# A change to a kernel

A Trainium2 kernel in Tile. Each change is traced through the code before it is run; then its result is given, and at the end why.

## The inputs

From the reference program:

~~~python
D_MODEL = 1024
BATCH = 1
SEQ = 256
DEPTH = 2
EPS = 1e-6
NEG_BIG = -1e30
CONV_A_WIDTH = D_MODEL
CONV_A_K = 3
ATTN_HEADS = 16
HEAD_DIM = 64
ATTN_WIDTH = ATTN_HEADS * HEAD_DIM
ROT_DIM = HEAD_DIM // 4
ROPE_THETA = 500000.0
DILATED_PATTERNS = ((128, 1), (512, 4), (2048, 16))
Q_BLOCK = 128
SSD_EXPAND = 2
SSD_WIDTH = SSD_EXPAND * D_MODEL
SSD_HEAD_DIM = 64
SSD_HEADS = SSD_WIDTH // SSD_HEAD_DIM
SSD_GROUPS = 4
SSD_STATE = 128
SSD_CONV_K = 5
SSD_CHUNK = 128
SSD_CONV_DIM = SSD_WIDTH + 2 * SSD_GROUPS * SSD_STATE
N_BRANCH = 3
D_FF = 4 * D_MODEL
IN_SIZES = (3 * CONV_A_WIDTH, 3 * ATTN_WIDTH, SSD_WIDTH, SSD_CONV_DIM, 2 * SSD_HEADS, N_BRANCH * D_MODEL)
D_IN_PROJ = 3 * CONV_A_WIDTH + 3 * ATTN_WIDTH + SSD_WIDTH + SSD_CONV_DIM + 2 * SSD_HEADS + N_BRANCH * D_MODEL
kernel_name = "hybrid_conv_dilattn_ssd_encoder"
_drawn_inputs = setup_inputs
def setup_inputs(seed: int = 0) -> dict:
    key = jax.random.key(seed)
    ks = jax.random.split(key, 20)
    f32 = jnp.float32
    nrm = lambda k, shape, scale: jax.random.normal(k, shape, f32) * scale
    x = jax.random.normal(ks[0], (BATCH, SEQ, D_MODEL), f32)
    offsets = jax.random.randint(ks[1], (BATCH, 1), 0, 1024, dtype=jnp.int32)
    positions = offsets + jnp.arange(SEQ, dtype=jnp.int32)[None, :]
    dt_init = jnp.exp(jax.random.uniform(ks[9], (DEPTH, 2, SSD_HEADS), f32, math.log(1e-3), math.log(1e-1)))
    return {
        "x": x,
        "positions": positions,
        "mix_norm_w": 1.0 + nrm(ks[2], (DEPTH, D_MODEL), 0.02),
        "w_in": nrm(ks[3], (DEPTH, D_MODEL, D_IN_PROJ), D_MODEL ** -0.5),
        "conv_a_w": nrm(ks[4], (DEPTH, CONV_A_K, CONV_A_WIDTH), CONV_A_K ** -0.5),
        "w_a_out": nrm(ks[5], (DEPTH, CONV_A_WIDTH, D_MODEL), CONV_A_WIDTH ** -0.5),
        "w_b_out": nrm(ks[6], (DEPTH, ATTN_WIDTH, D_MODEL), ATTN_WIDTH ** -0.5),
        "ssd_conv_w": nrm(ks[7], (DEPTH, SSD_CONV_K, SSD_CONV_DIM), SSD_CONV_K ** -0.5),
        "ssd_conv_b": nrm(ks[8], (DEPTH, SSD_CONV_DIM), 0.02),
        "ssd_a_log": jnp.log(jax.random.uniform(ks[10], (DEPTH, 2, SSD_HEADS), f32, 1.0, 16.0)),
        "ssd_dt_bias": dt_init + jnp.log(-jnp.expm1(-dt_init)),
        "ssd_d": 1.0 + nrm(ks[11], (DEPTH, SSD_HEADS), 0.02),
        "ssd_norm_w": 1.0 + nrm(ks[12], (DEPTH, SSD_WIDTH), 0.02),
        "w_c_out": nrm(ks[13], (DEPTH, SSD_WIDTH, D_MODEL), SSD_WIDTH ** -0.5),
        "w_o": nrm(ks[14], (DEPTH, D_MODEL, D_MODEL), D_MODEL ** -0.5),
        "mlp_norm_w": 1.0 + nrm(ks[15], (DEPTH, D_MODEL), 0.02),
        "w_ff1": nrm(ks[16], (DEPTH, D_MODEL, D_FF), D_MODEL ** -0.5),
        "w_ff2": nrm(ks[17], (DEPTH, D_FF, D_MODEL), D_FF ** -0.5),
        "final_norm_w": 1.0 + nrm(ks[18], (D_MODEL,), 0.02),
    }
def setup_inputs(seed=0):
    import zlib
    import numpy as np
    out = dict(_drawn_inputs(seed))
    spreads = {}
    factors = {'ssd_conv_b': 3.032, 'ssd_d': 8.0, 'ssd_norm_w': 4.662, 'final_norm_w': 2.91}
    for name, (base, spread) in spreads.items():
        noise = np.random.default_rng([zlib.crc32(name.encode()), seed]).standard_normal(out[name].shape)
        drawn = base * np.exp(spread * noise) if base else spread * noise
        out[name] = __import__('jax').numpy.asarray(drawn.astype(out[name].dtype))
    for name, factor in factors.items():
        out[name] = (out[name] * factor).astype(out[name].dtype)
    return out
~~~

## The kernel

This version passes the check below.

~~~python
import heapq
import math
from contextlib import ExitStack
import numpy as np
import concourse.bass as bass
import concourse.tile as tile
from concourse import mybir
from concourse._compat import with_exitstack
F32 = mybir.dt.float32
F32R = mybir.dt.float32r
I32 = mybir.dt.int32
AF = mybir.ActivationFunctionType
ALU = mybir.AluOpType
PSUM = bass.MemoryType.PSUM
P = 128
D = 1024
S = 256
DEPTH = 2
KT = 8
HEADS = 16
FF = 4 * D
EPS = 1e-6
C_MIXW, C_MLPW, C_CONVA, C_SCW, C_SCB, C_SNW, C_SD, C_DTB, C_ALOG, C_SGN = (
    0, 8, 16, 40, 160, 184, 200, 216, 217, 218)
NSMALL = 219
K_ID, K_CNT, K_TRI, K_MSK, K_INVF, K_ROT, K_ROTC, K_RSGN = (
    0, 128, 640, 1152, 1408, 1409, 1410, 1411)
NCONST = 1412
SWAP = [j + 8 if j < 8 else j - 8 if j < 16 else j for j in range(32)]
TWO_PI = 2.0 * math.pi
PRIO_W = 300
T2 = 4
ATT_DELAY = 5
SSD_EVERY = 3
CUM_BUFS = 4
Y_DELAY = 6
SSD_RESUME = 5
SSD_START = 4
GN_DELAY = 9, 9
GN_DELAY2 = 6, 5
def _bits(v, n):
    m, e = math.frexp(v)
    return math.ldexp(round(m * 2.0**n), e - n)
PI_1 = _bits(TWO_PI, 11)
PI_2 = _bits(TWO_PI - PI_1, 11)
PI_3 = TWO_PI - PI_1 - PI_2
class Slots:
    def __init__(self):
        self.now, self.seq, self.heap = 0, 0, []
    def launch(self, job, delay=0):
        heapq.heappush(self.heap, (self.now + delay, self.seq, job))
        self.seq += 1
    def tick(self):
        self.now += 1
        while self.heap and self.heap[0][0] <= self.now:
            _, seq, job = heapq.heappop(self.heap)
            d = next(job, None)
            if d is not None:
                heapq.heappush(self.heap, (self.now + max(d, 1), seq, job))
    def until(self, done):
        while not done():
            assert self.heap
            self.tick()
@with_exitstack
def trunk_kernel(ctx: ExitStack, tc: tile.TileContext, xT, pos, wst, wdt, small, fin, consts, out):
    nc = tc.nc
    PE, ACT, DVE, POOL = nc.tensor, nc.scalar, nc.vector, nc.gpsimd
    cpool = ctx.enter_context(tc.tile_pool(name="cpool", bufs=1))
    b8 = ctx.enter_context(tc.tile_pool(name="b8", bufs=11))
    wraw = ctx.enter_context(tc.tile_pool(name="wraw", bufs=4))
    wspl = ctx.enter_context(tc.tile_pool(name="wspl", bufs=3))
    tmp = ctx.enter_context(tc.tile_pool(name="tmp", bufs=1))
    dram = ctx.enter_context(tc.tile_pool(name="dram", bufs=1, space=bass.MemoryType.DRAM))
    psp = ctx.enter_context(tc.tile_pool(name="psp", bufs=1, space=PSUM))
    ctx.enter_context(tc.manual_schedule(engines={mybir.EngineType.PE}))
    x = cpool.tile([P, KT, S], F32, name="x")
    cst = cpool.tile([P, NCONST], F32, name="cst")
    sm = [cpool.tile([P, NSMALL], F32, name=f"sm{l}") for l in range(DEPTH)]
    posi = tmp.tile([P, S], I32, name="posi", tag="rt3")
    FIRST = 10**6
    with tc.high_priority(offset=FIRST):
        nc.scalar.dma_start(sm[0], small[0])
    for c2, rank in enumerate((0, 2, 4, 5)):
        with tc.high_priority(offset=FIRST - 10000 * rank):
            nc.sync.dma_start(x[:, 2 * c2 : 2 * c2 + 2, :], xT[:, 2 * c2 : 2 * c2 + 2, :])
    with tc.high_priority(offset=FIRST - 60000):
        nc.sync.dma_start(cst, consts)
    nc.gpsimd.dma_start(posi, pos.to_broadcast([P, S]))
    nc.gpsimd.dma_start(sm[1], small[1])
    ident = cst[:, K_ID : K_ID + 128]
    cntm = cst[:, K_CNT : K_CNT + 512].rearrange("p (q k) -> p q k", q=2)
    tri = cst[:, K_TRI : K_TRI + 512].rearrange("p (j l) -> p j l", j=4)
    ones = cpool.tile([P, 2], F32, name="ones")
    POOL.memset(ones, 1.0)
    epsc = cpool.tile([P, 1], F32, name="epsc")
    POOL.memset(epsc, EPS)
    msk = cst[:, K_MSK : K_MSK + 256].rearrange("p (d l) -> p d l", d=2)
    cosT = cpool.tile([P, S], F32, name="cosT")
    sinT = cpool.tile([P, S], F32, name="sinT")
    def bank(tag, bufs):
        return psp.tile([P, 512], F32, name=tag, tag=tag, bufs=bufs)
    def mmbank():
        return bank("mm", 4)
    def big(name, dt=F32R):
        return b8.tile([P, 8, 256], dt, name=name, tag="b8")
    def t2k(name):
        return tmp.tile([P, 2, 256], F32, name=name, tag="t2", bufs=T2)
    def halves(ps):
        return ps.rearrange("p (h s) -> p h s", h=2)
    slots = Slots()
    tick = slots.tick
    class Stream:
        def __init__(self, l):
            self.l, self.i = l, 0
        def load(self, src):
            rank = {(0, 1): 1, (0, 2): 3}.get((self.l, self.i))
            with tc.high_priority(offset=FIRST - 10000 * rank if rank else PRIO_W):
                raw = wraw.tile([P, 1024], F32, name="raw")
                nc.sync.dma_start(raw, src)
            with tc.high_priority(offset=PRIO_W):
                wh = wspl.tile([P, 1024], F32R, name="wh")
                wl = wspl.tile([P, 1024], F32R, name="wl")
                n = 512 if rank else 1024
                for i in range(0, 1024, n):
                    split_to(wh[:, i : i + n], wl[:, i : i + n], raw[:, i : i + n])
            return wh, wl
        def next(self):
            p, h = divmod(self.i, 2)
            self.i += 1
            return self.load(wst[self.l, p][:, h * 1024 : h * 1024 + 1024])
    def split_to(dst_h, dst_l, src):
        ACT.copy(dst_h, src)
        DVE.tensor_tensor(dst_l, src, dst_h.bitcast(F32), ALU.subtract)
    def product(ps, w, r, kts=range(8), first=True, last=True):
        wh, wl = (t.rearrange("p (k c) -> p k c", k=8) for t in w)
        rh, rl = r
        for kt in kts:
            PE.matmul(ps, wh[:, kt, :], rh[:, kt, :], start=first and kt == kts[0], stop=False,
                      skip_group_check=True)
            PE.matmul(ps, wh[:, kt, :], rl[:, kt, :], start=False, stop=False, skip_group_check=True)
            PE.matmul(ps, wl[:, kt, :], rh[:, kt, :], start=False, stop=last and kt == kts[-1],
                      skip_group_check=True)
            if kt % 4 == 3:
                tick()
    def chunks(st, n, r, kbs=None):
        ps = mmbank()
        for h in range(n):
            if kbs is None:
                product(ps[:, h * 256 : h * 256 + 256], st.next(), r)
            else:
                for kb in range(kbs):
                    product(ps[:, h * 256 : h * 256 + 256], st.next(), r[kb], range(8), kb == 0, kb == kbs - 1)
        return halves(ps)[:, 0:n, :]
    class Pairs:
        def __init__(self, name, n):
            self.t = [big(f"{name}{i}").rearrange("p (k q) s -> p k q s", q=2) for i in range(n)]
        def both(self, kt):
            return self.t[kt // 4][:, kt % 4].rearrange("p q s -> p (q s)")
        def part(self, kt, q, n=1):
            return self.t[kt // 4][:, kt % 4 : kt % 4 + n, q, :]
        def parts(self):
            return [(t[:, :, 0, :], t[:, :, 1, :]) for t in self.t]
    def crossed(st, r, kbs=1):
        ps = mmbank()
        for kb in range(kbs):
            wh, wl = (t.rearrange("p (k c) -> p k c", k=8) for t in st.next())
            for k in range(8):
                kt = 8 * kb + k
                PE.matmul(ps, wh[:, k, :], r.both(kt), start=kt == 0, stop=False, skip_group_check=True)
                PE.matmul(ps[:, 0:256], wl[:, k, :], r.part(kt, 0)[:, 0, :], start=False,
                          stop=kt == 8 * kbs - 1, skip_group_check=True)
                if k % 4 == 3:
                    tick()
        return ps
    def wide(st, r, sink, lag=0):
        rows = sum(h.shape[1] for h, _ in r)
        per = r[0][0].shape[1]
        for c in range(2):
            ps = [mmbank(), mmbank()]
            n = rows // 2
            ws = {}
            order = [(i, t) for i in range(n) for t in range(2)]
            for i, t in sorted(order, key=lambda a: (a[0] + lag * a[1], a[1])):
                if t == 0:
                    ws[i] = [t_.rearrange("p (k c) -> p k c", k=2) for t_ in st.next()]
                wh, wl = ws[i] if t == 0 else ws.pop(i)
                us = slice(t * 128, t * 128 + 128)
                for k in range(2):
                    kt = 2 * i + k
                    rh, rl = (t_[:, kt % per, us] for t_ in r[kt // per])
                    PE.matmul(ps[t], rh, wh[:, k, :], start=kt == 0, stop=False)
                    PE.matmul(ps[t], rh, wl[:, k, :], start=False, stop=False)
                    PE.matmul(ps[t], rl, wh[:, k, :], start=False, stop=kt == rows - 1)
                if i == n - 1:
                    sink(t, c, ps[t])
                tick()
    def half(tile_, t, c):
        v_ = tile_.rearrange("p a b -> p (a b)").rearrange("p (t c) -> p t c", t=2)
        return v_[:, t, c * 512 : c * 512 + 512]
    GROUPS = [(0, 2), (2, 2), (4, 2), (6, 1), (7, 1)]
    class Squares:
        def __init__(self):
            self.acc = tmp.tile([P, 2, 256], F32, name="sqa", bufs=2)
            self.n = 0
        def add(self, c):
            n = c.shape[1]
            if self.n == 0:
                assert n == 2
                ACT.activation(self.acc, c, AF.Square)
            else:
                sq = t2k("sq")
                ACT.activation(sq[:, 0:n, :], c, AF.Square)
                a = self.acc[:, 0:n, :]
                DVE.tensor_tensor(a, a, sq[:, 0:n, :], ALU.add)
            self.n += n
        def mean(self, n, sqrt):
            a = self.acc[:, 0, :]
            DVE.tensor_tensor(a, a, self.acc[:, 1, :], ALU.add)
            ps = bank("pt", 1)
            for t in range(2):
                PE.matmul(ps[:, t : t + 1], a[:, t * 128 : t * 128 + 128], ones[:, 0:1],
                          start=True, stop=True)
            ms = tmp.tile([P, 2], F32, name="ms", bufs=2)
            rs = tmp.tile([P, 2], F32, name="rs", bufs=2)
            if sqrt:
                ACT.activation(ms, ps[:, 0:2], AF.Sqrt, bias=epsc, scale=1.0 / n)
            else:
                DVE.tensor_scalar(ms, ps[:, 0:2], 1.0 / n, EPS, ALU.mult, ALU.add)
            DVE.reciprocal(rs, ms)
            return rs
    def bcast_tokens(rs):
        ps = bank("pt", 1)
        for t in range(2):
            PE.matmul(ps[:, t * 128 : t * 128 + 128], rs[:, t : t + 1].to_broadcast([P, P]), ident,
                      start=True, stop=True)
        return ps[:, 0:256]
    def scaled_split(dst, kt, wcol):
        h, lo = (dst.part(kt, q)[:, 0, :] for q in range(2)) if isinstance(dst, Pairs) else (
            t[:, kt, :] for t in dst)
        ACT.activation(h, x[:, kt, :], AF.Copy, scale=wcol)
        DVE.scalar_tensor_tensor(lo, x[:, kt, :], wcol, h.bitcast(F32), ALU.mult, ALU.subtract)
    def rotary_tables():
        pf = tmp.tile([P, S], F32, name="pf", tag="rt0")
        DVE.tensor_copy(pf, posi)
        ang = tmp.tile([P, S], F32, name="ang", tag="rt1")
        DVE.tensor_scalar(ang, pf, cst[:, K_INVF : K_INVF + 1], None, ALU.mult)
        MAG = 1.5 * 2.0**23
        k = tmp.tile([P, S], F32, name="rk", tag="rt2")
        DVE.tensor_scalar(k, ang, 1.0 / TWO_PI, MAG, ALU.mult, ALU.add)
        DVE.tensor_scalar(k, k, MAG, None, ALU.subtract)
        kh = tmp.tile([P, S], F32, name="rkh", tag="rt3")
        MAG2 = MAG * 4096.0
        DVE.tensor_scalar(kh, k, MAG2, None, ALU.add)
        DVE.tensor_scalar(kh, kh, MAG2, None, ALU.subtract)
        kl = tmp.tile([P, S], F32, name="rkl", tag="rt0")
        DVE.tensor_tensor(kl, k, kh, ALU.subtract)
        for kk, c in ((kh, PI_1), (kl, PI_1), (kh, PI_2), (kl, PI_2), (k, PI_3)):
            DVE.scalar_tensor_tensor(ang, kk, -c, ang, ALU.mult, ALU.add)
        lim = 3.1415925
        DVE.tensor_scalar(ang, ang, lim, -lim, ALU.min, ALU.max)
        sn = tmp.tile([P, S], F32, name="sn", tag="rt2")
        ACT.activation(sn, ang, AF.Sin)
        DVE.tensor_scalar(sinT, sn, cst[:, K_RSGN : K_RSGN + 1], None, ALU.mult)
        DVE.scalar_tensor_tensor(ang, ang, -1.0, ang, ALU.mult, ALU.max)
        DVE.tensor_scalar(ang, ang, -1.0, math.pi / 2, ALU.mult, ALU.add)
        cs = tmp.tile([P, S], F32, name="cs", tag="rt3")
        ACT.activation(cs, ang, AF.Sin)
        DVE.tensor_scalar(cosT, cs, cst[:, K_ROT : K_ROT + 1], cst[:, K_ROTC : K_ROTC + 1], ALU.mult, ALU.add)
    def final(st, r, r2):
        xt = big("xtok", F32).rearrange("p a b -> p (a b)").rearrange("p (t c) -> p t c", t=2)
        fw = big("finw", F32)[:, 0:4, :].rearrange("p a b -> p (a b)")
        nc.gpsimd.dma_start(fw, fin.to_broadcast([P, D]))
        ssq = tmp.tile([P, 2, 2], F32, name="ssq")
        ms = tmp.tile([P, 2], F32, name="msf")
        rs = tmp.tile([P, 2], F32, name="rsf")
        def turn_x():
            for t in range(2):
                for q in range(2):
                    tp = bank("s", 2)
                    for k in range(4):
                        PE.transpose(tp[:, k * 128 : k * 128 + 128],
                                     x[:, 4 * q + k, t * 128 : t * 128 + 128], ident)
                    ACT.copy(xt[:, t, q * 512 : q * 512 + 512], tp)
                    yield 1
        def sink(t, c, ps):
            h = slice(c * 512, c * 512 + 512)
            xv = xt[:, t, h]
            with tc.high_priority(offset=PRIO_W):
                DVE.scalar_tensor_tensor(xv, ps, r2[:, t : t + 1], xv, ALU.mult, ALU.add)
                sq = t2k("sq").rearrange("p a b -> p (a b)")
                ACT.activation(sq, xv, AF.Square, accum_out=ssq[:, t, c : c + 1])
                DVE.tensor_tensor(xv, xv, fw[:, h], ALU.mult)
            if c == 0:
                if t == 0:
                    load_sqrt(ssq[:, 0, 0:1])
                return
            s1 = ssq[:, t, 0:1]
            DVE.tensor_tensor(s1, s1, ssq[:, t, 1:2], ALU.add)
            ACT.activation(ms[:, t : t + 1], s1, AF.Sqrt, bias=epsc, scale=1.0 / D)
            DVE.reciprocal(rs[:, t : t + 1], ms[:, t : t + 1])
            ACT.activation(xt[:, t, 0:512], xt[:, t, 0:512], AF.Copy, scale=rs[:, t : t + 1])
            nc.scalar.dma_start(out[:, t, 0:512], xt[:, t, 0:512])
            DVE.tensor_scalar(xt[:, t, 512:1024], xt[:, t, 512:1024], rs[:, t : t + 1], None, ALU.mult)
            nc.sync.dma_start(out[:, t, 512:1024], xt[:, t, 512:1024])
        slots.launch(turn_x(), 2)
        wide(st, r, sink, 1)
        return None, None
    def layer(l, xw, squares):
        prm = sm[l]
        def col(c):
            return prm[:, c : c + 1]
        st = Stream(l)
        done = set()
        oy_free = [0]
        uh, ul = u = big("uh"), big("ul")
        norm = {}
        def norm_job():
            norm["rs"] = rs = squares.mean(D, True)
            yield 3
            pn = bcast_tokens(rs)
            for kt in range(KT):
                uf = tmp.tile([P, S], F32, name="uf", tag="cacc", bufs=4)
                DVE.scalar_tensor_tensor(uf, x[:, kt, :], col(C_MIXW + kt), pn, ALU.mult, ALU.mult)
                split_to(uh[:, kt, :], ul[:, kt, :], uf)
            if l == 0:
                rotary_tables()
            done.add("u")
        slots.launch(norm_job(), 3)
        v = big("v", F32)
        vv = v.rearrange("p a b -> p (a b)").rearrange("p (t c) -> p t c", t=2)
        def v_sink(t, c, ps):
            slots.until(lambda: "rs" in norm)
            ACT.activation(half(v, t, c), ps, AF.Copy, scale=norm["rs"][:, t : t + 1])
        wide(st, [xw], v_sink)
        assert "u" in done
        ssd = {}
        def dt_job(ps):
            r_ = tmp.tile([P, S], F32, name="dt_r", tag="rt0")
            DVE.tensor_scalar(r_, ps, col(C_DTB), None, ALU.add)
            ab = tmp.tile([P, S], F32, name="dt_ab", tag="rt1")
            DVE.scalar_tensor_tensor(ab, r_, -1.0, r_, ALU.mult, ALU.max)
            ex = tmp.tile([P, S], F32, name="dt_ex", tag="rt2")
            ACT.activation(ex, ab, AF.Exp, scale=-1.0)
            zero = tmp.tile([P, 1], F32, name="zero")
            dtcol = tmp.tile([P, 1], F32, name="dtcol")
            DVE.tensor_scalar(zero, ab[:, 0:1], 0.0, None, ALU.min)
            ACT.activation(dtcol, col(C_ALOG), AF.Exp, bias=zero)
            DVE.tensor_tensor(dtcol, dtcol, col(C_SGN), ALU.mult)
            DVE.tensor_scalar(ab, ex, 2.0, None, ALU.add)
            rc = tmp.tile([P, S], F32, name="dt_rc", tag="rt3")
            DVE.reciprocal(rc, ab)
            DVE.tensor_tensor(ex, ex, rc, ALU.mult)
            w_ = tmp.tile([P, S], F32, name="dt_w", tag="rt1")
            DVE.tensor_tensor(w_, ex, ex, ALU.mult)
            pl = tmp.tile([P, S], F32, name="dt_p", tag="rt3")
            DVE.tensor_scalar(pl, w_, 1.0 / 15.0, None, ALU.mult)
            for c in (13.0, 11.0, 9.0, 7.0, 5.0, 3.0):
                DVE.scalar_tensor_tensor(pl, pl, 1.0 / c, w_, ALU.add, ALU.mult)
            DVE.scalar_tensor_tensor(pl, pl, 1.0, ex, ALU.add, ALU.mult)
            DVE.tensor_scalar(r_, r_, 0.0, None, ALU.max)
            DVE.scalar_tensor_tensor(pl, pl, 2.0, r_, ALU.mult, ALU.add)
            DVE.tensor_scalar(pl, pl, dtcol, None, ALU.mult)
            yield 16
            tp = bank("pt", 1)
            for t in range(2):
                PE.transpose(tp[:, t * 128 : t * 128 + 128], pl[:, t * 128 : t * 128 + 128], ident)
            tpv = tp[:, 0:256].rearrange("p (t c) -> p t c", t=2)
            dtt = tmp.tile([P, 2, 128], F32, name="dtt", tag="rt2")
            DVE.tensor_scalar(dtt[:, :, 0:64], tpv[:, :, 0:64], 1.18e-38, None, ALU.max)
            DVE.tensor_copy(dtt[:, :, 64:128], tpv[:, :, 64:128])
            lnd = tmp.tile([P, 2, 64], F32, name="lnd")
            ACT.activation(lnd, dtt[:, :, 0:64], AF.Ln)
            yield 6
            pc = bank("pt", 1)
            pcv = pc[:, 0:128].rearrange("p (t c) -> p t c", t=2)
            for t in range(2):
                for d in range(2):
                    PE.matmul(pcv[:, t, d * 32 : d * 32 + 32], tri[:, 2 * d + t, :],
                              dtt[:, t, 64 + d * 32 : 96 + d * 32], start=True, stop=True)
            bs = tmp.tile([P, 2, 64], F32, name="bs")
            DVE.tensor_tensor(bs, lnd, pcv, ALU.subtract)
            cum = tmp.tile([P, 2, 64], F32, name="cum", tag="rt1")
            DVE.tensor_copy(cum, pcv)
            yield 10
            tp = bank("pt", 1)
            for t in range(2):
                PE.transpose(tp[0:64, t * 128 : t * 128 + 128], cum[:, t, :], ident)
            cumT = tmp.tile([64, S], F32, name="cumT", tag="rt3")
            ACT.copy(cumT, tp[0:64, 0:256])
            cumd = dram.tile([32, 2, S], F32, name="cumd", bufs=2)
            for d in range(2):
                nc.sync.dma_start(cumd[:, 1 - d, :], cumT[32 * d : 32 * d + 32, :])
            ssd["bs"], ssd["cum"] = bs, cumd
        ps = mmbank()[:, 0:256]
        product(ps, st.load(wdt[l]), u)
        slots.launch(dt_job(ps))
        xs = [big(f"xs{i}", F32) for i in range(2)]
        def xsr(ct):
            return xs[ct // 8][:, ct % 8, :]
        def conv5(raw, ps, wct):
            acc = tmp.tile([P, S], F32, name="cacc", bufs=4)
            wc = C_SCW + 5 * wct
            ACT.activation(acc, ps, AF.Identity, bias=col(C_SCB + wct), scale=col(wc + 2))
            for j in (0, 1, 3, 4):
                lo, hi = max(0, 2 - j), min(S, S + 2 - j)
                DVE.scalar_tensor_tensor(acc[:, lo:hi], raw[:, lo + j - 2 : hi + j - 2], col(wc + j),
                                         acc[:, lo:hi], ALU.mult, ALU.add)
            ACT.activation(raw, acc, AF.Silu)
        def decays(h):
            cr = tmp.tile([P, 4, P], F32, name="cr", bufs=CUM_BUFS)
            nc.scalar.dma_start(cr.rearrange("p (d t) l -> p d (t l)", d=2),
                              ssd["cum"][h : h + 1].to_broadcast([P, 2, S]))
            return cr
        def heads(ct):
            return [decays(2 * ct + j) for j in range(2)] if ct < 16 else None
        ahead = []
        def ssd_pair(g, hp, xt, cb, ar, crs):
            bs = ssd["bs"]
            ct = 4 * g + hp
            av = []
            for j in range(2):
                h = 2 * ct + j
                cr = crs[j]
                a = ar[(2 * ct + j) % len(ar)]
                av.append(a)
                lg = tmp.tile([P, 2, P], F32, name="lg", tag="cacc", bufs=4)
                POOL.tensor_tensor(lg, cr[:, 0::3, :], msk, ALU.add)
                DVE.tensor_tensor(cr[:, 1:3, :], cr[:, 1:3, :], msk, ALU.add)
                for t in range(2):
                    ACT.activation(lg[:, t, :], lg[:, t, :], AF.Exp,
                                   bias=bs[:, t, 32 * (1 - t) + h : 32 * (1 - t) + h + 1])
                for t in range(2):
                    ACT.activation(a[:, t * 256 : t * 256 + 256],
                                   cr[:, 2 - 2 * t : 4 - 2 * t, :].rearrange("p t l -> p (t l)"), AF.Exp,
                                   bias=bs[:, t, 32 * t + h : 32 * t + h + 1])
                ad = a.rearrange("p (q l) -> p q l", q=4)[:, 0::3, :]
                DVE.tensor_tensor(ad, ad, lg, ALU.add)
                DVE.tensor_tensor(a, a, cb, ALU.mult)
            ahead.append(heads(ct + 2))
            yield Y_DELAY
            while slots.now < oy_free[0]:
                yield 1
            oy_free[0] = slots.now + 2
            py = bank("oy", 1)
            for t in range(2):
                for j in range(2):
                    PE.matmul(py[j * 64 : j * 64 + 64, 0:256],
                              xt[:, t, hp * 128 + j * 64 : hp * 128 + j * 64 + 64],
                              av[j][:, t * 256 : t * 256 + 256], start=t == 0, stop=t == 1)
            xv = xsr(ct)
            DVE.scalar_tensor_tensor(xv, xv, col(C_SD + ct), py[:, 0:256], ALU.mult, ALU.add)
            done.add(("y", ct))
        def ssd_job():
            ar4 = big("ar", F32).rearrange("p (b c) s -> p b (c s)", b=4)
            ar2 = tmp.tile([P, 2, 512], F32, name="ar2")
            ar = [ar4[:, i, :] for i in range(4)] + [ar2[:, i, :] for i in range(2)]
            ahead.extend(heads(ct) for ct in range(2))
            for g in range(4):
                bc = bcs[g]
                xt = tmp.tile([P, 2, 512], F32, name="xt", bufs=2)
                cb = tmp.tile([P, 512], F32, name="cb", bufs=2)
                for t in range(2):
                    tx = bank("pt", 1)
                    for j in range(4):
                        PE.transpose(tx[:, j * 128 : j * 128 + 128],
                                     xsr(4 * g + j)[:, t * 128 : 128 + t * 128], ident)
                    with tc.high_priority(offset=PRIO_W):
                        ACT.copy(xt[:, t, :], tx)
                    if t == 0:
                        pb = bank("s", 2)
                        for i in range(2):
                            PE.matmul(pb[:, i * 256 : i * 256 + 256], bc[:, 0, i * 128 : i * 128 + 128],
                                      bc[:, 1, :], start=True, stop=True)
                        with tc.high_priority(offset=PRIO_W):
                            ACT.copy(cb, pb)
                        yield 1
                for hp in range(4):
                    while "qk" in done and ("att", SSD_RESUME) not in done:
                        yield 1
                    slots.launch(ssd_pair(g, hp, xt, cb, ar, ahead.pop(0)), 1)
                    yield SSD_EVERY
        bcs = []
        ah, al = big("ah"), big("al")
        for g in range(4):
            bc = tmp.tile([P, 2, 256], F32, name="bc", bufs=4)
            bcs.append(bc)
            y = chunks(st, 2, u)
            ACT.copy(bc, y)
            conv5(bc[:, 0, :], y[:, 0, :], 16 + g)
            conv5(bc[:, 1, :], y[:, 1, :], 20 + g)
            av = []
            for q in range(2):
                t_ = t2k("ca")
                ACT.copy(t_, chunks(st, 2, u))
                av.append(t_)
                c0 = 4 * g + 2 * q
                y = chunks(st, 2, u)
                ACT.copy(xs[c0 // 8][:, c0 % 8 : c0 % 8 + 2, :], y)
                for h in range(2):
                    conv5(xsr(c0 + h), y[:, h, :], c0 + h)
            bgt, ca = av
            cx = t2k("cx")
            DVE.tensor_tensor(cx, chunks(st, 2, u), ca, ALU.mult)
            for h in range(2):
                wc = C_CONVA + 3 * (2 * g + h)
                DVE.tensor_scalar(ca[:, h, :], cx[:, h, :], col(wc + 1), None, ALU.mult)
                DVE.scalar_tensor_tensor(ca[:, h, 1:S], cx[:, h, 0 : S - 1], col(wc), ca[:, h, 1:S],
                                         ALU.mult, ALU.add)
                DVE.scalar_tensor_tensor(ca[:, h, 0 : S - 1], cx[:, h, 1:S], col(wc + 2), ca[:, h, 0 : S - 1],
                                         ALU.mult, ALU.add)
            DVE.tensor_tensor(ca, ca, bgt, ALU.mult)
            split_to(ah[:, 2 * g : 2 * g + 2, :], al[:, 2 * g : 2 * g + 2, :], ca)
        slots.launch(ssd_job(), SSD_START)
        mix = big("mix", F32)
        def gate(dst):
            wide(st, [u], lambda t, c, ps: ACT.activation(half(dst, t, c), ps, AF.Tanh, scale=0.5))
        ga = big("ga", F32)
        gate(ga)
        wide(st, [(ah, al)], lambda t, c, ps: DVE.scalar_tensor_tensor(
            half(mix, t, c), half(ga, t, c), 1.0, ps, ALU.add, ALU.mult))
        bh, bl = big("bh"), big("bl")
        scr = big("scr", F32).rearrange("p (b c) s -> p b c s", b=4)
        def attention(c, qk):
            scs, prts = [], []
            sps = [bank("s", 2), bank("s", 2)]
            for t in range(2):
                for j in range(2):
                    rows = slice(j * 64, j * 64 + 64)
                    PE.matmul(sps[j][:, t * 256 : t * 256 + 256], qk[rows, 0, t * 128 : t * 128 + 128],
                              qk[rows, 1, :], start=True, stop=True)
            for j, sp in enumerate(sps):
                sc = scr[:, (2 * c + j) % 4]
                scs.append(sc)
                mx = tmp.tile([P, 2], F32, name="mx", bufs=4)
                den = tmp.tile([P, 2], F32, name="den", bufs=4)
                rden = tmp.tile([P, 2], F32, name="rden", bufs=4)
                for t in range(2):
                    DVE.tensor_tensor_reduce(sc[:, t, :], sp[:, t * 256 : t * 256 + 256], cntm[:, t, :],
                                             1.0, -3.0e38, ALU.add, ALU.max, mx[:, t : t + 1])
                DVE.tensor_scalar(mx, mx, -0.125, None, ALU.mult)
                for t in range(2):
                    ACT.activation(sc[:, t, :], sc[:, t, :], AF.Exp, bias=mx[:, t : t + 1], scale=0.125,
                                   accum_out=den[:, t : t + 1])
                DVE.reciprocal(rden, den)
                for t in range(2):
                    ACT.activation(sc[:, t, :], sc[:, t, :], AF.Copy, scale=rden[:, t : t + 1])
            yield 2
            yield 3
            for j in range(2):
                tp = bank("pt", 1)
                for kb in range(2):
                    for t in range(2):
                        PE.transpose(tp[:, kb * 256 + t * 128 : kb * 256 + t * 128 + 128],
                                     scs[j][:, t, kb * 128 : kb * 128 + 128], ident)
                prt = tmp.tile([P, 512], F32, name="prt", bufs=2)
                prts.append(prt)
                with tc.high_priority(offset=PRIO_W):
                    ACT.copy(prt, tp)
                yield 2 + j
            while slots.now < oy_free[0]:
                yield 1
            oy_free[0] = slots.now + 2
            po = bank("oy", 1)
            for kb in range(2):
                for j in range(2):
                    hd = 2 * c + j
                    PE.matmul(po[j * 64 : j * 64 + 64, 0:256], vv[:, kb, hd * 64 : hd * 64 + 64],
                              prts[j][:, kb * 256 : kb * 256 + 256], start=kb == 0, stop=kb == 1)
            with tc.high_priority(offset=PRIO_W):
                ACT.copy(bh[:, c, :], po[:, 0:256])
                DVE.tensor_tensor(bl[:, c, :], po[:, 0:256], bh[:, c, :].bitcast(F32), ALU.subtract)
            done.add(("att", c))
            if c == 7:
                done.add("attention")
        done.add("qk")
        cosb = cosT.unsqueeze(1).to_broadcast([P, 2, 256])
        sinb = sinT.unsqueeze(1).to_broadcast([P, 2, 256])
        for c in range(8):
            psv = chunks(st, 2, u)
            qk = tmp.tile([P, 2, 256], F32, name="qk", bufs=2)
            sw = t2k("sw")
            DVE.tensor_tensor(qk, psv, cosb, ALU.mult)
            DVE.stream_shuffle(sw, psv, SWAP)
            DVE.tensor_tensor(sw, sw, sinb, ALU.mult)
            DVE.tensor_tensor(qk, qk, sw, ALU.add)
            slots.launch(attention(c, qk), ATT_DELAY)
        def gated_add(g_):
            def sink(t, c, ps):
                th, m = half(g_, t, c), half(mix, t, c)
                DVE.scalar_tensor_tensor(th, th, 1.0, ps, ALU.add, ALU.mult)
                DVE.tensor_tensor(m, m, th, ALU.add)
            return sink
        gb = big("gb", F32)
        gate(gb)
        slots.until(lambda: "attention" in done)
        wide(st, [(bh, bl)], gated_add(gb))
        ch = [big(f"ch{i}") for i in range(2)]
        cl = [big(f"cl{i}") for i in range(2)]
        def group_norm(g, xg, sq):
            last = g == 3
            with tc.high_priority(offset=2 * PRIO_W if last else 0):
                rs = sq.mean(512, True)
            yield GN_DELAY2[last]
            with tc.high_priority(offset=2 * PRIO_W if last else 0):
                pn = bcast_tokens(rs)
                for j in range(4):
                    ct = 4 * g + j
                    xv = xg[:, j, :]
                    DVE.scalar_tensor_tensor(xv, xv, col(C_SNW + ct), pn, ALU.mult, ALU.mult)
                    split_to(ch[ct // 8][:, ct % 8, :], cl[ct // 8][:, ct % 8, :], xv)
            done.add(("norm", g))
        for g in range(4):
            xg = xs[g // 2][:, (4 * g) % 8 : (4 * g) % 8 + 4, :]
            sq = Squares()
            for q in range(2):
                sz = t2k("sz")
                ACT.activation(sz, chunks(st, 2, u), AF.Silu)
                slots.until(lambda: ("y", 4 * g + 2 * q + 1) in done and ("y", 4 * g + 2 * q) in done)
                xq = xg[:, 2 * q : 2 * q + 2, :]
                DVE.tensor_tensor(xq, xq, sz, ALU.mult)
                sq.add(xq)
            slots.launch(group_norm(g, xg, sq), GN_DELAY[g == 3])
        gc = big("gc", F32)
        gate(gc)
        slots.until(lambda: ("norm", 3) in done)
        mh, ml = big("mh"), big("ml")
        mixv = mix.rearrange("p a b -> p (a b)").rearrange("p (t c) -> p t c", t=2)
        def turn(kt, n):
            tp = bank("s", 2)
            for k in range(n):
                for t in range(2):
                    PE.transpose(tp[:, k * 256 + t * 128 : k * 256 + t * 128 + 128],
                                 mixv[:, t, (kt + k) * 128 : (kt + k) * 128 + 128], ident)
            tv = halves(tp)[:, 0:n, :]
            with tc.high_priority(offset=2 * PRIO_W):
                ACT.mul(mh[:, kt : kt + n, :], tv, 0.5)
                DVE.scalar_tensor_tensor(ml[:, kt : kt + n, :], tv, 0.5, mh[:, kt : kt + n, :].bitcast(F32),
                                         ALU.mult, ALU.subtract)
        def turn_job(c):
            for k in range(2):
                turn(4 * c + 2 * k, 2)
                yield 1
            done.add(("mix", c))
        add_c = gated_add(gc)
        def c_sink(t, c, ps):
            with tc.high_priority(offset=2 * PRIO_W if c else 0):
                add_c(t, c, ps)
            if t == 1 and c == 0:
                slots.launch(turn_job(0), 6)
        wide(st, [(ch[0], cl[0]), (ch[1], cl[1])], c_sink, 1)
        xm = Pairs("xm", 2)
        sq = Squares()
        m = mh, ml
        head = [st.next() for _ in range(3)]
        ps = [mmbank(), mmbank()]
        outs = [ps[i // 2][:, (i % 2) * 256 : (i % 2) * 256 + 256] for i in range(4)]
        for i in range(2):
            product(outs[i], head[i], m, range(0, 4), i == 0, False)
        turn(4, 2)
        turn(6, 2)
        product(outs[2], head[2], m, range(0, 4), True, False)
        for i in range(2):
            product(outs[i], head[i], m, range(4, 8), False, True)
        for c0, n in GROUPS:
            if c0 == 0:
                y = halves(ps[0])
            elif c0 == 2:
                product(outs[2], head[2], m, range(4, 8), False, True)
                product(outs[3], st.next(), m)
                y = halves(ps[1])
            else:
                y = chunks(st, n, m)
            xv = x[:, c0 : c0 + n, :]
            DVE.tensor_tensor(xv, xv, y, ALU.add)
            for kt in range(c0, c0 + n):
                scaled_split(xm, kt, col(C_MLPW + kt))
            sq.add(xv)
        last = l + 1 == DEPTH
        r2 = {}
        def mlp_norm():
            rs = sq.mean(D, False)
            if last:
                r2["t"] = rs
            else:
                yield 3
                r2["c"] = tmp.tile([P, S], F32, name="r2", tag="rt0")
                ACT.copy(r2["c"], bcast_tokens(rs))
        slots.launch(mlp_norm(), 4)
        sr = Pairs("sr", 8)
        for c2 in range(16):
            r1 = t2k("r1")
            for h in range(2):
                ps = crossed(st, xm)
                ACT.copy(r1[:, h, :], ps[:, 256:512])
                DVE.tensor_tensor(r1[:, h, :], r1[:, h, :], ps[:, 0:256], ALU.add)
            hs, ls = (sr.part(2 * c2, q, 2) for q in range(2))
            DVE.scalar_tensor_tensor(r1, r1, 0.0, r1, ALU.max, ALU.mult)
            ACT.copy(hs, r1)
            DVE.tensor_tensor(ls, r1, hs.bitcast(F32), ALU.subtract)
        assert r2
        if last:
            return final(st, sr.parts(), r2["t"])
        nxt = big("xwh"), big("xwl")
        squares = Squares()
        for c0, n in GROUPS:
            t2 = t2k("t2")[:, 0:n, :]
            for h in range(n):
                ps = crossed(st, sr, 4)
                ACT.copy(t2[:, h, :], ps[:, 256:512])
                DVE.tensor_tensor(t2[:, h, :], t2[:, h, :], ps[:, 0:256], ALU.add)
            DVE.tensor_tensor(t2, t2, r2["c"].unsqueeze(1).to_broadcast([P, n, 256]), ALU.mult)
            xv = x[:, c0 : c0 + n, :]
            DVE.tensor_tensor(xv, xv, t2, ALU.add)
            for kt in range(c0, c0 + n):
                scaled_split(nxt, kt, sm[l + 1][:, C_MIXW + kt : C_MIXW + kt + 1])
            squares.add(xv)
            if c0 == 4:
                load_sqrt(squares.acc[:, 0, 0:1])
        return nxt, squares
    warm = cpool.tile([P, 1], F32, name="warm")
    def load_sqrt(a):
        ACT.activation(warm, a, AF.Sqrt)
    load_sqrt(epsc)
    xw = big("xwh"), big("xwl")
    squares = Squares()
    for c2 in range(4):
        for kt in (2 * c2, 2 * c2 + 1):
            scaled_split(xw, kt, sm[0][:, C_MIXW + kt : C_MIXW + kt + 1])
        squares.add(x[:, 2 * c2 : 2 * c2 + 2, :])
    for l in range(DEPTH):
        xw, squares = layer(l, xw, squares)
def _blocks(w):
    k, n = w.shape
    return w.reshape(k // 1024, 8, P, n // P, P).transpose(3, 0, 2, 1, 4)
def _wide(w):
    k = w.shape[0]
    return list(w.reshape(k // 256, 2, P, 2, 512).transpose(3, 0, 2, 1, 4).reshape(k // 128, P, 1024))
def _weight_stream(w_in, w_a, w_b, w_c, w_o, w1, w2, last):
    seq = []
    oa, oq, oz, ox, og = 0, 3072, 6144, 8192, 11328
    inb = {o: _blocks(w_in[:, o : o + n])[:, 0] for o, n in
           ((oa, 3072), (oq, 2048), (oz, 2048), (ox, 3072))}
    xb, ab = inb[ox], inb[oa]
    seq += _wide(w_in[:, oq + 2048 : oq + 3072])
    for g in range(4):
        seq += [xb[16 + g], xb[20 + g], ab[2 * g], ab[2 * g + 1]]
        seq += [xb[4 * g], xb[4 * g + 1], ab[8 + 2 * g], ab[9 + 2 * g]]
        seq += [xb[4 * g + 2], xb[4 * g + 3], ab[16 + 2 * g], ab[17 + 2 * g]]
    seq += _wide(w_in[:, og : og + 1024]) + _wide(w_a)
    for c in range(8):
        seq += [inb[oq][c], inb[oq][8 + c]]
    seq += _wide(w_in[:, og + 1024 : og + 2048]) + _wide(w_b)
    seq += list(inb[oz]) + _wide(w_in[:, og + 2048 : og + 3072]) + _wide(w_c)
    for w in (w_o, w1) + (() if last else (w2,)):
        wb = _blocks(w)
        for c in range(wb.shape[0]):
            seq += list(wb[c])
    if last:
        seq += _wide(w2)
    n = len(seq)
    out = np.empty((n // 2, P, 2, 1024), np.float32)
    for i, b in enumerate(seq):
        out[i // 2, :, i % 2, :] = b.reshape(P, 1024)
    return out.reshape(n // 2, P, 2048)
def _constants():
    c = np.zeros((P, NCONST), np.float32)
    i = np.arange(P)
    c[:, K_ID : K_ID + 128] = np.eye(P)
    q = np.arange(S)[:, None]
    k = np.arange(S)[None, :]
    cnt = (np.abs(q - k) <= 64).astype(np.int64) + (q % 4 == k % 4) + (q % 16 == k % 16)
    lg = np.where(cnt > 0, 8.0 * np.log(np.maximum(cnt, 1)), -1e30).astype(np.float32)
    c[:, K_CNT : K_CNT + 512] = lg.reshape(2, P, S).transpose(1, 0, 2).reshape(P, 512)
    t, l = i[:, None], i[None, :]
    for j, m in enumerate((-(t > l).astype(np.float32), t <= l, t >= l, -(t < l).astype(np.float32))):
        c[:, K_TRI + 128 * j : K_TRI + 128 * j + 128] = m
    c[:, K_MSK : K_MSK + 128] = np.where(l <= t, 0.0, -1e30)
    c[:, K_MSK + 128 : K_MSK + 256] = np.where(l >= t, 0.0, -1e30)
    inv = np.array([1.0, 0.1939227432012558, 0.03760603070259094, 0.007292664609849453, 0.0014142135623842478,
                    0.00027424818836152554, 5.3182957344688475e-05, 1.0313385246263351e-05], np.float32)
    d = i % 64
    rot = d < 16
    c[:, K_INVF] = np.where(rot, inv[d % 8], 0.0)
    c[:, K_ROT] = rot
    c[:, K_ROTC] = ~rot
    c[:, K_RSGN] = np.where(d < 8, -1.0, np.where(rot, 1.0, 0.0))
    return c
def _cm(v):
    return np.moveaxis(v.reshape(v.shape[:-1] + (-1, P)), -1, 0)
def kernel(**inputs):
    import concourse.bacc as bacc
    from concourse.bass_utils import run_bass_kernel_spmd
    a = {k: np.asarray(v) for k, v in inputs.items()}
    wst = np.stack([
        _weight_stream(a["w_in"][l], a["w_a_out"][l], a["w_b_out"][l], a["w_c_out"][l], a["w_o"][l],
                       a["w_ff1"][l], a["w_ff2"][l], l + 1 == DEPTH) for l in range(DEPTH)])
    dtw = a["w_in"][:, :, 11264:11328]
    dtw = np.concatenate([dtw, dtw], axis=2)
    wdt = np.stack([_blocks(dtw[l])[0, 0].reshape(P, 1024) for l in range(DEPTH)])
    small = np.zeros((DEPTH, P, NSMALL), np.float32)
    for l in range(DEPTH):
        s = small[l]
        s[:, C_MIXW : C_MIXW + 8] = _cm(a["mix_norm_w"][l])
        s[:, C_MLPW : C_MLPW + 8] = _cm(a["mlp_norm_w"][l])
        s[:, C_CONVA : C_CONVA + 24] = _cm(a["conv_a_w"][l]).transpose(0, 2, 1).reshape(P, 24)
        s[:, C_SCW : C_SCW + 120] = _cm(a["ssd_conv_w"][l]).transpose(0, 2, 1).reshape(P, 120)
        s[:, C_SCB : C_SCB + 24] = _cm(a["ssd_conv_b"][l])
        s[:, C_SNW : C_SNW + 16] = _cm(a["ssd_norm_w"][l])
        s[:, C_SD : C_SD + 16] = _cm(np.repeat(a["ssd_d"][l], 64))
        s[:, C_DTB] = np.tile(a["ssd_dt_bias"][l].reshape(64), 2)
        s[64:, C_ALOG] = a["ssd_a_log"][l].reshape(64)
        s[:64, C_SGN] = 1.0
        s[64:, C_SGN] = -1.0
    fin = np.ascontiguousarray(a["final_norm_w"].reshape(1, D))
    xT = np.ascontiguousarray(a["x"][0].T.reshape(KT, P, S).transpose(1, 0, 2))
    pos = np.ascontiguousarray(a["positions"].reshape(1, S))
    feeds = [("xT", xT), ("pos", pos), ("wst", wst), ("wdt", wdt), ("small", small), ("fin", fin),
             ("consts", _constants())]
    nc = bacc.Bacc("TRN2", target_bir_lowering=False, num_devices=1)
    arrays, args = {}, []
    for name, arr in feeds:
        arr = np.ascontiguousarray(arr)
        arrays[f"in_{name}_dram"] = arr
        args.append(nc.dram_tensor(f"in_{name}_dram", arr.shape, mybir.dt.from_np(arr.dtype),
                                   kind="ExternalInput").ap())
    args.append(nc.dram_tensor("out_0_dram", (P, 2, D), F32, kind="ExternalOutput").ap())
    with tile.TileContext(nc) as tc:
        trunk_kernel(tc, *args)
    r = run_bass_kernel_spmd(nc, [arrays], core_ids=[0])
    o = np.asarray(r.results[0]["out_0_dram"]).reshape(P, 2, D)
    return np.ascontiguousarray(o.transpose(1, 0, 2).reshape(1, S, D))
~~~

## The check

Each version is built for the chip and then run in the instruction-level simulator with its race detector on. The run must end, and the outputs must be finite and agree with the reference within bounds. A version can fail by a data race, a semaphore race, a deadlock, NaN or inf, wrong values, a read of memory that it has not written, or a refusal by the build. The simulator fills memory that was never written with NaN and refuses most reads of bytes that still belong to an earlier tile. Tile gives a tile its slot at its first write; tiles of one tag take their slots in the order in which the code first writes them, while other ready work may be reordered; a deadlock over slots is found when the kernel is built.

## Change 1, to the kernel above

~~~diff
--- before.py
+++ after.py
@@ -75,18 +75,19 @@
     ctx.enter_context(tc.manual_schedule(engines={mybir.EngineType.PE}))
     x = cpool.tile([P, KT, S], F32, name="x")
     cst = cpool.tile([P, NCONST], F32, name="cst")
+    cosT = cpool.tile([P, S], F32, name="cosT")
+    posi = cosT.bitcast(I32)
     sm = [cpool.tile([P, NSMALL], F32, name=f"sm{l}") for l in range(DEPTH)]
-    posi = tmp.tile([P, S], I32, name="posi", tag="rt3")
     FIRST = 10**6
-    with tc.high_priority(offset=FIRST):
-        nc.scalar.dma_start(sm[0], small[0])
-    for c2, rank in enumerate((0, 2, 4, 5)):
-        with tc.high_priority(offset=FIRST - 10000 * rank):
-            nc.sync.dma_start(x[:, 2 * c2 : 2 * c2 + 2, :], xT[:, 2 * c2 : 2 * c2 + 2, :])
-    with tc.high_priority(offset=FIRST - 60000):
-        nc.sync.dma_start(cst, consts)
-    nc.gpsimd.dma_start(posi, pos.to_broadcast([P, S]))
-    nc.gpsimd.dma_start(sm[1], small[1])
+    def at(rank):
+        return tc.high_priority(offset=FIRST - 10000 * rank)
+    with at(0):
+        nc.scalar.dma_start(sm[0][:, 0:C_MLPW], small[0][:, 0:C_MLPW])
+    for k in range(0, 8, 2):
+        with at(k):
+            nc.sync.dma_start(x[:, k : k + 2, :], xT[:, k : k + 2, :])
+    with at(8):
+        nc.sync.dma_start(cst[:, K_ID:K_CNT], consts[:, K_ID:K_CNT])
     ident = cst[:, K_ID : K_ID + 128]
     cntm = cst[:, K_CNT : K_CNT + 512].rearrange("p (q k) -> p q k", q=2)
     tri = cst[:, K_TRI : K_TRI + 512].rearrange("p (j l) -> p j l", j=4)
@@ -94,8 +95,13 @@
     POOL.memset(ones, 1.0)
     epsc = cpool.tile([P, 1], F32, name="epsc")
     POOL.memset(epsc, EPS)
+    def held(gate, *loads):
+        for dst, src in loads:
+            POOL.tensor_copy(dst[:, 0:1], gate)
+            nc.gpsimd.dma_start(dst, src)
+    held(x[:, 7, 0:1], (sm[0][:, C_MLPW:NSMALL], small[0][:, C_MLPW:NSMALL]),
+         (cst[:, K_MSK:NCONST], consts[:, K_MSK:NCONST]))
     msk = cst[:, K_MSK : K_MSK + 256].rearrange("p (d l) -> p d l", d=2)
-    cosT = cpool.tile([P, S], F32, name="cosT")
     sinT = cpool.tile([P, S], F32, name="sinT")
     def bank(tag, bufs):
         return psp.tile([P, 512], F32, name=tag, tag=tag, bufs=bufs)
@@ -113,14 +119,16 @@
         def __init__(self, l):
             self.l, self.i = l, 0
         def load(self, src):
-            rank = {(0, 1): 1, (0, 2): 3}.get((self.l, self.i))
-            with tc.high_priority(offset=FIRST - 10000 * rank if rank else PRIO_W):
-                raw = wraw.tile([P, 1024], F32, name="raw")
-                nc.sync.dma_start(raw, src)
-            with tc.high_priority(offset=PRIO_W):
+            rank = {(0, 1): 1, (0, 2): 3, (0, 3): 5}.get((self.l, self.i))
+            n = 512 if rank else 1024
+            raw = wraw.tile([P, 1024], F32, name="raw")
+            for i in range(0, 1024, n):
+                with at(rank + i // 512) if rank else tc.high_priority(offset=PRIO_W):
+                    q = nc.scalar if rank == 1 and i == 0 else nc.sync
+                    q.dma_start(raw[:, i : i + n], src[:, i : i + n])
+            with at(rank) if rank else tc.high_priority(offset=PRIO_W):
                 wh = wspl.tile([P, 1024], F32R, name="wh")
                 wl = wspl.tile([P, 1024], F32R, name="wl")
-                n = 512 if rank else 1024
                 for i in range(0, 1024, n):
                     split_to(wh[:, i : i + n], wl[:, i : i + n], raw[:, i : i + n])
             return wh, wl
@@ -323,9 +331,10 @@
                 DVE.scalar_tensor_tensor(uf, x[:, kt, :], col(C_MIXW + kt), pn, ALU.mult, ALU.mult)
                 split_to(uh[:, kt, :], ul[:, kt, :], uf)
             if l == 0:
-                rotary_tables()
+                held(uh[:, 7, 0:1].bitcast(F32), (posi, pos.to_broadcast([P, S])),
+                     (cst[:, K_CNT:K_MSK], consts[:, K_CNT:K_MSK]), (sm[1], small[1]))
             done.add("u")
-        slots.launch(norm_job(), 3)
+        slots.launch(norm_job(), 3 if l else 7)
         v = big("v", F32)
         vv = v.rearrange("p a b -> p (a b)").rearrange("p (t c) -> p t c", t=2)
         def v_sink(t, c, ps):
@@ -391,6 +400,9 @@
             for d in range(2):
                 nc.sync.dma_start(cumd[:, 1 - d, :], cumT[32 * d : 32 * d + 32, :])
             ssd["bs"], ssd["cum"] = bs, cumd
+            if l == 0:
+                yield 4
+                rotary_tables()
         ps = mmbank()[:, 0:256]
         product(ps, st.load(wdt[l]), u)
         slots.launch(dt_job(ps))
@@ -721,11 +733,17 @@
     def load_sqrt(a):
         ACT.activation(warm, a, AF.Sqrt)
     load_sqrt(epsc)
+    zeros = tmp.tile([P, S], F32, name="zeros", tag="rt0")
+    DVE.memset(zeros, 0.0)
+    idle = bank("s", 2)
+    for i in range(5):
+        PE.matmul(idle[:, 0:256], zeros[:, 0:128], zeros, start=True, stop=True)
     xw = big("xwh"), big("xwl")
     squares = Squares()
+    for kt in range(KT):
+        with at(kt):
+            scaled_split(xw, kt, sm[0][:, C_MIXW + kt : C_MIXW + kt + 1])
     for c2 in range(4):
-        for kt in (2 * c2, 2 * c2 + 1):
-            scaled_split(xw, kt, sm[0][:, C_MIXW + kt : C_MIXW + kt + 1])
         squares.add(x[:, 2 * c2 : 2 * c2 + 2, :])
     for l in range(DEPTH):
         xw, squares = layer(l, xw, squares)
~~~

### Trace

1. The hunks, in order.
- `cosT` is declared earlier, and `posi` becomes `cosT.bitcast(I32)` in place of an `rt3` tile.
- The loads of `sm[0]` and `cst` are cut up: `sm[0][:, 0:8]` on scalar and `cst[:, 0:128]` on sync; `x` stays in four pairs.
- `held` is new: POOL copies one column from a gate, then a gpsimd DMA follows. Its first call loads `sm[0][:, 8:219]` and `cst[:, 1152:1412]`.
- `Stream.load` issues the ranked loads in two halves, one of them on the scalar queue.
- `norm_job` swaps `rotary_tables()` for a second `held`, and its delay in layer 0 is 7.
- `dt_job` runs `rotary_tables()` at its end in layer 0.
- New `zeros` (tag `rt0`), five matmuls into an `s` bank, and `scaled_split` calls under `at(kt)` ahead of all `squares.add`.

2. Coverage of the constants. `cst` has 1412 columns: 0:128 come by sync, 1152:1412 by the first `held`, and 128:1152 (`K_CNT:K_MSK`) by the second. No column is missed. `sm[0]` gets 0:8 and 8:219, and `NSMALL` is 219. `sm[1]` is loaded whole by the second `held`. `posi` gets all 256 columns.

3. Does any reader come, in program order, before the line that loads its bytes? The opening `scaled_split` calls and layer 0's `uf` read only `C_MIXW + kt`, columns 0 to 7, written by the first DMA. `ident` is written before `bcast_tokens` is traced. `tri` is read in `dt_job` after `yield 16`; the second `held` is traced inside `norm_job`, and `assert "u" in done` stands before `dt_job` is launched. `cntm` is read in attention, later still. `sm[1]` is first read at the end of layer 0. `K_INVF`, `K_ROT`, `K_ROTC` and `K_RSGN` lie in 1408 to 1411, inside the first `held`. Every reader follows its loader, so the tracked dependency exists.

4. The gate copies. `POOL.tensor_copy(dst[:, 0:1], gate)` writes column 0 of the destination, then the DMA overwrites the whole range, column 0 included. Both write column 0 of the destination, so the DMA waits on the copy. The Trainium skill says two Pool instructions are not ordered across Q7 cores, but the second step here is a DMA behind a generated semaphore wait. Could a stale copied value survive? Only if the DMA landed first, and the write-after-write edge excludes that. The gate `x[:, 7, 0:1]` is written by the fourth `x` DMA, traced above. The gate `uh[:, 7, 0:1]` is written by `split_to` at `kt = 7`, just above. All operands are in SBUF, which GpSimd may access. For `posi` the copy casts a finite fp32 to int32, and the result is then overwritten.

5. The `cosT` alias. The chain is: POOL copy, DMA of positions, `DVE.tensor_copy(pf, posi)`, a long DVE and ACT chain, `cs`, and last `DVE.tensor_scalar(cosT, cs, ...)`. The last write depends by data on `pf`, so it cannot precede the read of the positions. The two dtypes are 4 bytes wide, so the view keeps shape [128, 256]. The tile methods `rearrange` and `unsqueeze` are called directly on tiles elsewhere; `bitcast` is printed on slices only, a small residue of doubt. The alias is safe in data.

6. Is `rotary_tables` traced before attention reads `cosT`? `dt_job` starts on the first tick after its launch and yields 16, 6, 10 and 4, so the tables are traced about 37 ticks in. Each `g` trip of the following loop has 6 calls of `chunks(st, 2, u)`, 12 products, 2 ticks each: 24 ticks, 96 in four trips. Tick 37 falls in the second trip, well before the attention loop.

7. Slots of `rt0` to `rt3` around the moved call. First writes on `rt0`: `zeros`, `dt_r`, `pf`, `kl`, later `r2`. On `rt1`: `dt_ab`, `dt_w`, `cum`, `ang`. On `rt2`: `dt_ex`, `dtt`, `rk`, `sn`. On `rt3`: `dt_rc`, `dt_p`, `cumT`, `rkh`, `cs`. Does a later tile need an earlier one alive? `pf` needs `dt_r` done, and it was last read in forming `pl`. `ang` needs `cum` done, read by the two transposes traced before. `rk` needs `dtt` done, read by the `pc` matmuls. `rkh` needs `cumT` done, read by the two `cumd` DMAs. Inside, `kl` takes `rt0` after `pf` was read into `ang`; `sn` takes `rt2` after the last read of `k`; `cs` takes `rt3` after `kh`. No holder waits on its successor.

8. The delay of 7. `wide` for `v` has n = 4 and 8 ticks per `c`. The order is (0,0), (0,1), ... (3,0), (3,1). At the sink of (3,0) six ticks have passed; `slots.until` ticks once, now = 7, `norm_job` starts and sets `norm["rs"]`. It resumes at 10, while `c = 1` runs, and adds `"u"`. The loop ends at 17, so the assertion holds. On PE the `mean` matmuls stand after the (3,0) matmuls and need only `squares` and `ones`; nothing there waits on a later PE instruction. The `mm` tag has 4 banks, and the two trips of `c` use 4. The `pt` bank passes from `mean` to `bcast_tokens` after the square root reads it.

9. `Stream.load`. `next` increments `i` first, so ranks 1, 3 and 5 go to the first three blocks; at `st.load(wdt[0])` `i` is 8, no rank. For rank 1 the halves are `raw[:, 0:512]` by scalar and `raw[:, 512:1024]` by sync, disjoint. The split loop uses the same `n`, so each split reads one loaded half. For unranked blocks `n` is 1024 and one DMA is issued. The three ranked blocks fit 4 `raw` and 3 `wh`/`wl` slots with no wait for release. The scalar and sync queues carry no order between them, but each split waits on its own half's semaphore.

10. The idle matmuls. `zeros` is written in full by the memset, then read as lhsT [128,128] and rhs [128,256], both fp32, as other matmuls here use. Output is 256 fp32 columns in one `s` bank, `start=True, stop=True`. Banks: 4 + 1 + 1 + 2 = 8, unchanged. All five writers are TensorE, all from one row tile, and the Trainium skill says matmuls complete in program order, so no collision arises. Does the stale bank reach anyone? The next `s` tile is `pb`, whose first matmul has `start=True`; nobody reads `idle`.

11. The reordered start. All eight `scaled_split` calls, then four `squares.add`. `x` is only read, `xw` parts are disjoint, and `squares.add` keeps its order on `sqa` and `t2`. Values are the same. The new names `at`, `held`, `zeros`, `idle` shadow nothing used; the parameter `gate` is local to `held`.

12. Weighing. Each suspicion closed on data: coverage, order of readers, slot chains, ticks. The riskiest new access is `posi` living in `cosT`; the line `DVE.tensor_copy(pf, posi)`, on which the final write of `cosT` depends, closes it. What remains is whether the builder takes `bitcast` on a tile and a never-read PSUM tile; nothing printed speaks against either. The forecast is that the version passes.

Verdict before the run: it passes the check (chance of passing: 88 in 100).

### Result

The version passed the check. It also gave the right result on a Trainium2 chip.

## Why change 1 passed

A near version deadlocked:

~~~text
DeadlockException: Deadlock detected!
Tile pf_1025 (needed by I-1026, InstTensorCopy from kernel.py::252) is waiting for a slot of tag 'rt0' of pool 'tmp' (bufs=1); all of that tag's slots are held by dt_r_405.
Tile dt_rc_417 (needed by I-418, InstReciprocal from kernel.py::360) is waiting for a slot of tag 'rt3' of pool 'tmp' (bufs=1); all of that tag's slots are held by posi_81.
Tile wh_811 (needed by I-813, InstTensorCopy from kernel.py::140) is waiting for a slot of tag 'wh' (without tag= or offset=, a tile's tag is its name) of pool 'wspl' (bufs=3); all of that tag's slots are held by wh_696, wh_734, wh_781.
[cut]
~~~

From that version to this one:

~~~diff
--- before.py
+++ after.py
@@ -76,6 +76,7 @@
     x = cpool.tile([P, KT, S], F32, name="x")
     cst = cpool.tile([P, NCONST], F32, name="cst")
+    cosT = cpool.tile([P, S], F32, name="cosT")
+    posi = cosT.bitcast(I32)
     sm = [cpool.tile([P, NSMALL], F32, name=f"sm{l}") for l in range(DEPTH)]
-    posi = tmp.tile([P, S], I32, name="posi", tag="rt3")
     FIRST = 10**6
     def at(rank):
@@ -102,5 +103,4 @@
          (cst[:, K_MSK:NCONST], consts[:, K_MSK:NCONST]))
     msk = cst[:, K_MSK : K_MSK + 256].rearrange("p (d l) -> p d l", d=2)
-    cosT = cpool.tile([P, S], F32, name="cosT")
     sinT = cpool.tile([P, S], F32, name="sinT")
     def bank(tag, bufs):
@@ -402,4 +402,5 @@
             ssd["bs"], ssd["cum"] = bs, cumd
             if l == 0:
+                yield 4
                 rotary_tables()
         ps = mmbank()[:, 0:256]
~~~

The likeliest break was a slot cycle from moving `rotary_tables()` behind `dt_job`'s arithmetic. `posi = cosT.bitcast(I32)` prevents it: the positions then live in `cpool` and hold no `rt3` slot.

The near version kept `posi` as a tile of tag `rt3` with one buffer. Its message gives both edges. `dt_rc_417` waits for `rt3`, held by `posi_81`. `posi` is freed only after `DVE.tensor_copy(pf, posi)`, and `pf_1025` waits for `rt0`, held by `dt_r_405`. `dt_r` is last read in `DVE.scalar_tensor_tensor(pl, pl, 2.0, r_, ALU.mult, ALU.add)`, whose `pl` derives from `rc`, the tile `dt_rc`. The ring closes. The `wh_811` line is likely a consequence.

The original kernel also had `posi` in `rt3`, but ran `rotary_tables()` inside `norm_job`, so `pf` was first written before `dt_r`.

In the passing version `rt3` carries `dt_rc`, `dt_p`, `cumT`, `rkh`, `cs`, each freed by work that needs no later `rt3` tile. Sharing bytes with `cosT` is safe because `cosT`'s final write descends by data from `pf`. The rule, a tile keeps its slot until its last access, comes from the message and Tile's slot allocation. `yield 4` does not touch this cycle; its separate effect was not run.

The trace in hindsight. Step 7 decided it: it walks the first writes on `rt0` to `rt3` around the moved call and finds no holder waiting on its successor; step 5 closes the alias that takes `posi` out of `rt3`. Neither spells out the cycle that `posi` in `rt3` would have made.

Recounted: 37 ticks against 24 per `g` trip and 96 in all (step 6), start at 7, resumption at 10, end at 17 (step 8), 8 PSUM banks (step 10).

Step 5's "a small residue of doubt" about `bitcast` on a whole tile and step 12's doubt about a never-read PSUM tile rested on unprinted builder behaviour. The build accepted both, which settles them.

To carry over. When a block is moved behind other users of its single-buffer tags, check that no input it still has to read sits in a slot which those earlier users need before the block's own first tile can get one.
